# A change to a kernel

A Trainium2 kernel in raw Bass. Each change is traced through the code before it is run; then its result is given, and at the end why.

## The inputs

From the reference program:

~~~python
D_MODEL = 2048
BATCH = 1
SEQ = 256
DEPTH = 1
HEAD_DIM = 64
N_HEADS_SWA = 16
N_KV_SWA = 2
N_HEADS_FOX = 16
WINDOW = 128
BLOCK = 128
D_FF = 5632
CONV_WIDTH = 3
EPS = 1e-6
D_SWA = N_HEADS_SWA * HEAD_DIM
D_KV_SWA = N_KV_SWA * HEAD_DIM
D_FOX = N_HEADS_FOX * HEAD_DIM
D_MIX = D_SWA + D_FOX
D_IN = D_SWA + 2 * D_KV_SWA + 3 * D_FOX + N_HEADS_FOX
HEAD_DIM_2 = 128
DIL_PATTERNS = ((128, 1), (512, 4), (2048, 16))
A_HEADS_PER_GROUP = 4
A_HEADS = A_HEADS_PER_GROUP * len(DIL_PATTERNS)
A_OUT = A_HEADS_PER_GROUP * HEAD_DIM_2
B_HEADS = 8
B_WIDTH = B_HEADS * HEAD_DIM_2
MOBA_BLOCK = 256
MOBA_TOPK = 3
MOBA_CHUNK = 32
N_HEADS_TOTAL = A_HEADS + B_HEADS
N_BUCKETS = 32
MAX_DISTANCE = 2048
D_FF_2 = 4 * D_MODEL
SCALE = HEAD_DIM_2 ** -0.5
A_QKV = 3 * A_HEADS * HEAD_DIM_2
B_QKV = 3 * B_WIDTH
IN_WIDTH = A_QKV + B_QKV + 2 * D_MODEL
_drawn_inputs = setup_inputs
def setup_inputs(seed=0):
    out = dict(first_inputs(seed))
    for name, value in second_inputs(seed + 1).items():
        if name != "x":
            out[name + "_2"] = value
    return out
def setup_inputs(seed=0):
    import zlib
    import numpy as np
    out = dict(_drawn_inputs(seed))
    spreads = {}
    factors = {'conv_b': 3.313,
     'g_mix_2': 8.0,
     'q_norm_a_2': 8.0,
     'k_norm_a_2': 8.0,
     'q_norm_b_2': 8.0,
     'k_norm_b_2': 8.0,
     'g_mlp_2': 4.324}
    for name, (base, spread) in spreads.items():
        noise = np.random.default_rng([zlib.crc32(name.encode()), seed]).standard_normal(out[name].shape)
        drawn = base * np.exp(spread * noise) if base else spread * noise
        out[name] = __import__('jax').numpy.asarray(drawn.astype(out[name].dtype))
    for name, factor in factors.items():
        out[name] = (out[name] * factor).astype(out[name].dtype)
    return out
~~~

## The kernel

This version passes the check below. Parts that the changes do not touch are left out, as marked.

~~~python
from contextlib import ExitStack
import numpy as np
import concourse.bass as bass
from concourse import mybir
F32 = mybir.dt.float32
F32R = mybir.dt.float32r
ALU = mybir.AluOpType
ACT = mybir.ActivationFunctionType
AX = mybir.AxisListType
P = 128
T = 256
D = 2048
KT = D // P
# ... lines 14 to 37 left out
AHEAD = 3
WIDE = {"up1_0": 4, "up2_0": 3}
# ... lines 40 to 85 left out
class Stage:
    def __init__(self, name, iters, units, blocks, mtiles, prev):
# ... lines 88 to 103 left out
        self.wide = name in ("up1_0", "up2_0")
        self.scaled = {"pre": 3, "in1": 4, "mix2": 2}.get(name, 4 if name[:3] == "up2" else 0)
# ... lines 106 to 114 left out
    def splits(self, p):
        until = self.start[p] // self.blocks + AHEAD if p < self.nm - 1 else self.units - 1 + AHEAD
        before = self.start[p - 1] // self.blocks + AHEAD if p else AHEAD - 1
        return range(before + 1, until + 1)
def make_stages():
# ... lines 120 to 122 left out
    add("pre", 1, 3, 16, [16] * 3)
# ... lines 124 to 129 left out
    add("mix2", KT, 4, 11, [16, 16, 4, 8])
    add("out2", 4, 4, 16, [16] * 4)
# ... lines 132 to 135 left out
class Chain:
    def __init__(self, eng, sem, per, index):
        self.eng, self.sem, self.per, self.base, self.n = eng, sem, per, index * per, 0
    def __call__(self, ins):
        ins.then_inc(self.sem, 1)
        self.n += 1
        self.eng.wait_ge(self.sem, self.base + self.n)
    def end(self):
        assert self.n == self.per, (self.n, self.per)
def build(nc, dram, out):
    stages = make_stages()
    ST = {s.name: s for s in stages}
# ... lines 148 to 152 left out
    with ctx:
# ... lines 154 to 196 left out
        def IN2_SLOT(j):
            return (2 * (ST["in2"].rbase % RAW_SLOTS) + j) % 8
# ... lines 199 to 226 left out
        def par(name, k=0, n=1):
            o = PV[name]
            if isinstance(k, int):
# ... lines 230 to 251 left out
        nsq, nfold, nsum, nms, npow, nbc, ncopy = (
            sem(f"norm_{n}") for n in ("sq", "fold", "sum", "ms", "pow", "spread", "copied"))
# ... lines 254 to 258 left out
        z_c, lf_mm, lf_copy, c_mm, c_done = (sem(f"forget_{n}") for n in ("step", "turned", "copied", "summed", "ready"))
# ... lines 260 to 263 left out
            sem(f"head_norm_{n}") for n in ("sq", "turned", "ms", "pow", "done", "keys"))
        y_step, sqy, sqa, yg = sem("y_step"), sem("y_squared"), sem("squares_added"), sem("y_gained")
        u_scaled, conv_step, gelu_done, u_used, u_done = (
            sem(f"hidden_{n}") for n in ("scaled", "conv", "gelu", "product", "copied"))
        r_done = sem("relu_squared")
        sig_done, mix_c, mixed_done = sem("sigmoid_done"), sem("gated"), sem("mixed_done")
        x_added, res_dve, x_done = (sem(f"x_{n}") for n in ("added", "residual", "done"))
        stored = sem("stored")
        NORM_BEFORE = {"up1_0": (3,), "in2": (5,)}
        NORM_IN = {"pre": 0, "up1_0": 4, "in2": 6, "up2_0": 7}
        GAIN = {0: "pre_mix", 1: "pre_ffn", 2: "g_mix2", 4: "g_mlp2"}
        FILL = {"pre": 0, "up1_0": 1, "in2": 2, "out2": 3, "up2_0": 4}
        ACC_DONE = {0: (nfold, 5), 4: (nfold, 10), 6: (nfold, 15), 1: (o_acc, 15), 2: (o_acc, 16),
                    3: (sqa, KT - 1), 5: (sqa, 2 * (KT - 1)), 7: (sqa, 3 * (KT - 1))}
        FILL_IN = {3: (4, 2, 5), 5: (4, 2, 5)}
        ATTENTION_TILES = 16 + A_SLOTS + B_HEADS
        GROUP = {"A": (0, (0, 1, 2)), "3": (1, (3,)), "4": (2, (4,))}
        ST_NOW = [None, None, None, None]
        def tile_of(tensor, i):
            if isinstance(i, int):
                return tensor[:, i, :]
            return tensor[:, bass.ds(i, 1), :].rearrange("p a t -> p (a t)")
        SPLIT_LATER = ("mix2",)
# ... lines 287 to 293 stand in the diff
            return "after" if is_wide(st, it) and p == WIDE[st.name] - 1 or st.name == "pre" and p else "before"
        def input_of(st, p):
            on_a = st.name == "out1" or st.name[:3] in ("dn1", "up2") or (st.name == "mix2" and p >= 2)
            return aS if on_a else hS
        def is_wide(st, it):
            return st.wide and isinstance(it, int) and it == 0
        def accumulator(st, it, p):
            if st.name == "mix2" and p >= 2:
                return SB[p - 2]
            if st.name == "pre" and p == 2:
                return SB[2]
            if is_wide(st, it) and st.name == "up1_0":
                return (G[st.bank(0)], G[st.bank(1)], SB[2], SB[3])[p]
            if is_wide(st, it):
                return (G[st.bank(0)], SB[2], SB[3], G[st.bank(1)])[p]
            return G[st.bank(p)]
        RESIDUAL = ((0, 1), (1, 2), (2, 4), (4, 6), (6, 8), (8, 10), (10, 12), (12, 14), (14, 16))
        RES_STEPS = 2 * len(RESIDUAL)
        def residual_done(n, t):
            group = [t in range(a, b) for a, b in RESIDUAL].index(True)
            return res_dve, RES_STEPS * (n // 2 - 2) + 2 * group + 2
        def wait_x(eng, n, t):
            if n == 0 and t % 4 == 0:
                eng.wait_ge(x_in[t // 4], 16)
            elif n and t in [a for a, _ in RESIDUAL]:
                eng.wait_ge(*residual_done(n, t))
        def residual(eng, chain, a, b):
            tiles = slice(a, b)
            r = SB[1][:, 0:T].unsqueeze(1).to_broadcast([P, b - a, T])
            chain(eng.tensor_tensor(y[:, tiles, :], y[:, tiles, :], r, ALU.mult))
            chain(eng.tensor_tensor(x[:, tiles, :], x[:, tiles, :], y[:, tiles, :], ALU.add))
        COPIED = {n: i + 1 for i, n in enumerate((0, 1, 2, 4, 6, 7))}
        FOLD_BASE = {0: 0, 4: 5, 6: 10}
        def last_product(st, name, it):
            return name == "M3" and isinstance(it, int) and it == ST[st].iters - 1
        def product(eng, st, name, it):
# ... lines 330 to 333 left out
            eng.wait_ge(gelu_done, j + 1)
            eng.wait_ge(conv_step, 3 * (2 * j + 2))
            if last_product(st, name, it):
                eng.wait_ge(a_ready, 16 + j)
            eng.tensor_tensor(o, cv[p - 1], cv[p], ALU.mult).then_inc(u_used, 1)
            eng.wait_ge(u_used, j + 1)
            eng.tensor_copy(dst[:, 0:T], o).then_inc(u_done, 1)
            eng.wait_ge(u_done, j + 1)
            eng.tensor_tensor(dst[:, T:], o, dst[:, 0:T].bitcast(F32), ALU.subtract).then_inc(a_ready, 1)
        def fold(eng, n, first, last):
            for i in range(first, last):
                if i:
                    eng.wait_ge(nfold, FOLD_BASE[n] + i)
                if i < 3:
                    eng.wait_ge(nsq, 4 * (n // 2 - 1 if n else 0) + i + 2)
                    dst, src = y[:, 0:4, :], y[:, 4 * i + 4:4 * i + 8, :]
                else:
                    h = 2 if i == 3 else 1
                    dst, src = y[:, 0:h, :], y[:, h:2 * h, :]
                eng.tensor_tensor(dst, dst, src, ALU.add).then_inc(nfold, 1)
        STEPS = {
            "in1": [("P1", 1, 2), ("P2", 2, 2), ("P3", 3, 2),
                    ("S1", 0, 1), ("T0", 0, 1), ("E1", 0, 1), ("V", 1, 1), ("D1", 1, 1), ("O0", 1, 1),
                    ("R0", 1, 0), ("S0", 2, 0), ("T1", 2, 1), ("E0", 2, 0), ("D0", 3, 0), ("R1", 3, 0),
                    ("O1", 3, 1)],
        }
        CARRIED = {
            "out1": ("in1", {0: ("S1", "T0", "E1", "V"), 0.5: ("D1", "O0"), 1: ("sums1", "T1"), 1.5: ("spread1", "O1"),
                             2: ("sums2",), 2.5: ("spread2",)}),
            "mix2": ("in2", {0: ("Q4",), 0.5: ("R4", "T3"), 1: ("O3", "B4"), 1.5: ("S4", "D4"), 2: ("T4",), 2.5: ("O4",)})}
        for _n in [s.name for s in stages if s.name.startswith("up")]:
            STEPS[_n] = [("X0", 1, 0), ("X1", 2, 0), ("F0", 2, 0), ("X2", 3, 0), ("F1", 3, 0), ("G0", 3, 0),
                         ("X3", 0, 1), ("F2", 0, 1), ("M1", 0, 1), ("F3", 1, 1), ("G2", 1, 1), ("M3", 2, 1)
                         ] if _n[2] == "1" else [("F0", 2, 0), ("F1", 3, 0), ("F2", 0, 1), ("F3", 1, 1)]
        STEPS["out1"] = [("Y0", 3, 0), ("Y1", 5, 0), ("Y2", 7, 0), ("Y3", 1, 1)]
# ... lines 369 to 377 stand in the diff
                ST_NOW[engine] = source
# ... lines 379 to 385 stand in the diff
                for p in range(st.nm):
                    for name, pos, wrap in steps:
                        if pos == p and (wrap == 0 or (wrap == 1 and not first) or (wrap == 2 and first)):
                            step(name, it - 1 if wrap == 1 else it)
                    mtile(st, it, p, last)
            n = st.iters
            lo = 0
# ... lines 393 to 398 stand in the diff
                lo = 2
            elif wraps or n == 1 or st.name == "mix2":
                body(0, True, n == 1)
                lo = 1
            if n - 1 > lo:
                with eng.Fori(lo, n - 1) as it:
                    body(it, False, False)
            if n > 1:
                body(n - 1, False, True)
            for name, pos, wrap in sorted(steps, key=lambda s: s[1]):
                if wrap == 1 and not (carry and st.name == "in1"):
                    step(name, n - 1)
        block = ctx.enter_context(nc.Block())
        @block.sync
        def _(sp):
            def load(st, it, k, halves=(0, 1)):
                for half in halves:
                    h = st.piece(it, k, half)
                    slot = (st.rbase + 2 * k + half) % RAW_SLOTS
                    a, b = (0, st.half) if half == 0 else (st.half, st.blocks)
                    if not (isinstance(it, int) and h < RAW_SLOTS):
                        sp.wait_ge(lo_done, h - (RAW_SLOTS - 1))
                    row = it * st.units + k
                    src = dram[st.name]
                    src = src[row] if isinstance(row, int) else src[bass.ds(row, 1)].rearrange("a p c -> (a p) c")
                    sp.dma_start(raw[:, slot, 0:(b - a) * P], src[:, a * P:b * P]).then_inc(landed[slot], 16)
            def load_in2(it, k):
                st = ST["in2"]
# ... lines 427 to 451 left out
            for st in stages:
# ... lines 453 to 457 left out
                def one(it):
                    if st.name == "in2":
                        if it:
                            sp.wait_ge(bias_used, 5 * (it - 1) + 3)
                        load_bands(it, range(3))
                    for k in range(1 if st.name == "pre" else 0, st.units):
                        if st.name == "in2":
                            if k == 10:
                                if it:
                                    sp.wait_ge(bias_used, 5 * it)
                                load_bands(it, range(3, 5))
                            load_in2(it, k)
                        else:
                            load(st, it, k)
                if st.iters == 1 or st.name == "in2":
                    for i in range(st.iters):
                        one(i)
                    if st.name == "pre":
                        sp.dma_start(cs[:, m0:], cs_d[:, m0:]).then_inc(masks_in, 16)
                        sp.dma_start(tab[:, :], dram["tab"]).then_inc(masks_in, 16)
                else:
                    with sp.Fori(0, st.iters) as it:
                        one(it)
            for m in range(KT):
# ... lines 482 to 489 stand in the diff
            A_BASE[f"up1_{c}"] = n_a
            n_a += n
        A_BASE["in2"] = n_a
        n_a += A_SLOTS + B_HEADS
        for c in range(F2T // KT):
            A_BASE[f"up2_{c}"] = n_a
            n_a += KT
        last1, last2 = f"dn1_{len(CHUNKS1) - 1}", f"dn2_{F2T // KT - 1}"
        NORMS = [("x", D), (0, N_SWA * HD1), (1, N_FOX * HD1), (0, D), ("x", D), (0, D), ("x", D), (0, D)]
        def w0(v):
            return not isinstance(v, int) or v > 0
        @block.tensor
        def _(pe):
            def mm(o, w, m, start, stop):
                return pe.matmul(o, w, m, start=start, stop=stop, skip_group_check=False)
            def idle_work(n):
                for _ in range(n):
                    mm(SB[3][:, 0:T], ident, cs[:, 0:T], True, True)
            def wide_start(st):
                n = WIDE[st.name]
                together = TOGETHER if st.name == "up1_0" else KT
                pe.wait_ge(ev_done, st.g(0, 0) - (0 if st.name == "up1_0" else 1))
                for kk, p in [(kk, p) for kk in range(together) for p in range(n)] + [
                        (kk, p) for p in range(n) for kk in range(together, KT)]:
                    if p == 0:
                        pe.wait_ge(h_ready, KT * FILL[st.name] + kk + 1)
                    act = input_of(st, 0)[:, kk, :]
                    slot = (st.ubase + p) % W_SLOTS
                    if kk in (0, st.half):
                        pe.wait_ge(lo_done, st.piece(0, p, 0 if kk == 0 else 1) + 1)
                    bank = accumulator(st, 0, p)
                    h_w, l_w = (w[:, slot, kk * P:(kk + 1) * P] for w in (whi, wlo))
                    if kk < KT - 1:
                        one = mm(bank[:, :], h_w, act, kk == 0, False)
                        mm(bank[:, T:], l_w, act[:, 0:T], False, False)
                        if kk == 0 and p == 0 and st.name not in NORM_BEFORE:
# ... lines 526 to 531 left out
            def mtile(st, it, p, last):
# ... lines 533 to 535 left out
                    return
                carried(0, st, it, p, step)
                g = st.g(it, p)
                acc_bank = accumulator(st, it, p)
                X = input_of(st, p)
                first_block = {("out1", 1): 8, ("mix2", 3): A_SLOTS}.get((st.name, p % 2 if st.name == "out1" else p), 0)
                f = g - 1
                if st.name == "pre" and p == 2:
                    f = 0
                if st.name == "mix2":
                    f = g - 3 if not isinstance(it, int) or it else (f if p < 2 else 0)
                if st.name == "up1_0" and isinstance(it, int) and it == 1 and p < 2:
                    f = g - 3
                if st.name == "out2" and isinstance(it, int) and it == 0 and p < 2:
                    f = ST["out2"].g(0, 0) - 2
                if is_wide(st, it):
                    f = st.g(0, 0)
                if w0(f):
                    pe.wait_ge(ev_done, f)
                n = st.mtiles[p]
                spreads = st.name in NORM_IN and isinstance(it, int) and it == 0 and p == (3 if st.wide else 2)
                for kk in range(n):
                    if kk == n // 2:
# ... lines 559 to 566 stand in the diff
                        norm_spread(NORM_IN[st.name])
                    flat = st.start[p] + kk
                    k, within = flat // st.blocks, flat % st.blocks
                    slot = (st.ubase + k) % W_SLOTS
                    if within in (0, st.half):
                        pe.wait_ge(lo_done, st.piece(it, k, 0 if within == 0 else 1) + 1)
                    if p == 0 and st.name in FILL and FILL[st.name] is not None:
                        pe.wait_ge(h_ready, KT * FILL[st.name] + kk + 1)
                    if st.name[:2] == "dn" and p == 0:
                        pe.wait_ge(a_ready, A_BASE["up" + st.name[2:]] + kk + 1)
                    if kk == 0 and (st.name, p) in (("mix2", 2), ("mix2", 3)):
                        pe.wait_ge(a_ready, A_BASE["in2"] + A_SLOTS + B_HEADS - (2 if p == 2 else 0))
                    if st.name == "out1" and p < 2 and kk in (0, n - 1):
                        pe.wait_ge(a_ready, 14 if kk == 0 else 15 + p)
                    act = X[:, first_block + kk, :]
                    h_w, l_w = (w[:, slot, within * P:(within + 1) * P] for w in (whi, wlo))
                    if kk < n - 1:
                        one = mm(acc_bank[:, :], h_w, act, kk == 0, False)
                        mm(acc_bank[:, T:], l_w, act[:, 0:T], False, False)
                    else:
                        one = mm(acc_bank[:, T:], l_w, act[:, 0:T], False, False)
                        end = mm(acc_bank[:, :], h_w, act, False, True)
                        end.then_inc(mt_done, 1)
# ... lines 590 to 592 left out
            def in2_stage(st):
                for it in range(st.iters):
                    for s in range(HEADS_IT):
                        h = 5 * it + s
                        g = st.g(it, s)
                        for kk in range(KT):
                            if kk % 2 == 0:
                                for name, of in in2_due(it, s, kk // 2):
                                    if name == "norm6":
                                        norm_sums(6)
                                    elif name == "spread6":
                                        norm_spread(6)
                                    else:
                                        step(name, of)
                            u = KG * s + kk // KPG
                            slot = (st.ubase + u) % W_SLOTS
                            if kk % KPG == 0:
                                pe.wait_ge(lo_done, st.piece(it, u, 2) + 1)
                            if kk == 0:
                                pe.wait_ge(ev_done, g - 1 if h else g)
                            if h == 0:
                                pe.wait_ge(h_ready, KT * FILL["in2"] + kk + 1)
                            o = kk % KPG * 3 * P
                            h_w, l_w = (w[:, slot, o:o + 3 * P] for w in (whi, wlo))
                            for half in range(2):
                                acc_bank = in2_acc(h, half)[:, 0:3 * P]
                                x_h = hS[:, kk, half * P:(half + 1) * P]
                                x_l = hS[:, kk, T + half * P:T + (half + 1) * P]
                                one = mm(acc_bank, x_h, h_w, kk == 0, False)
                                mm(acc_bank, x_h, l_w, False, False)
                                end = mm(acc_bank, x_l, h_w, False, kk == KT - 1)
                                if half == 0 and kk % KPG == 0 and (h or kk):
                                    one.then_inc(unit_used, 1)
                        end.then_inc(mt_done, 1)
            def norm_sums(n):
# ... lines 628 to 646 left out
            def norm_spread(n):
# ... lines 648 to 657 left out
            def scores(b, it):
                q = 2 * it + b
                pe.wait_ge(ev_done, ST["in1"].g(it, 0 if b == 0 else 2) + 1)
# ... lines 661 to 677 left out
            def step(name, it):
                if name[:4] == "sums":
                    norm_sums(int(name[4]))
                elif name[:6] == "spread":
                    norm_spread(int(name[6]))
                elif name == "P1":
                    pe.wait_ge(rows_in_sb, 1)
                    pe.wait_ge(ev_done, ST["pre"].g(0, 1) + 1)
# ... lines 686 to 701 left out
                elif name == "V":
                    pe.wait_ge(ev_done, ST["in1"].g(it, 3) + 1)
# ... lines 704 to 727 left out
                elif name[0] == "B":
                    s = int(name[1])
                    h = 5 * it + s
                    pe.wait_ge(ev_done, ST["in2"].g(it, s) + 1)
# ... lines 732 to 768 left out
            for st in stages:
                for n in NORM_BEFORE.get(st.name, ()):
                    norm_sums(n)
                    norm_spread(n)
# ... lines 773 to 779 left out
                else:
                    run_stage(pe, st, step, mtile)
        @block.scalar
        def _(act):
            def split(st, it, k, halves=(0, 1)):
                slot = (st.ubase + k) % W_SLOTS
                u = st.u(it, k)
                if w0(u - W_SLOTS + 1) and not (isinstance(it, int) and u < W_SLOTS):
# ... lines 788 to 803 left out
            def splits(st, it, p, last):
                for v in st.splits(p):
                    if v < st.units:
                        split(st, it, v)
                    elif not last:
                        split(st, it + 1, v - st.units)
                    elif st.next:
                        split(st.next, 0, v - st.units)
            def in2_stage(st):
                for it in range(st.iters):
                    for s in range(HEADS_IT):
                        for q in range(POINTS):
                            for name, of in in2_due(it, s, q):
                                if name == "spread6":
                                    spread(6)
                                elif name != "norm6":
                                    step(name, of)
                            if q % 2 == 0 and (it, s, q) != (0, 0, 0):
                                look_ahead(st, it, KG * s + q // 2)
            def look_ahead(st, it, k):
                k += AHEAD
                if k < st.units:
                    split(st, it, k)
                elif it < st.iters - 1:
# ... lines 828 to 844 stand in the diff
                act.wait_ge(mt_done, g + 1)
                if w0(g - 1):
# ... lines 847 to 855 stand in the diff
                    act.activation(sq2[:, :], sq2[:, :], ACT.Exp).then_inc(z_c, 1)
                    act.wait_ge(z_c, 3)
                    act.activation(sq2[:, :], sq2[:, :], ACT.Ln, bias=1.0).then_inc(z_c, 1)
                if st.name == "mix2" and p < 2:
                    act.wait_ge(ev_done, g + 1)
                    act.activation(og[:, p, :], og[:, p, :], ACT.Sigmoid).then_inc(sig_done, 1)
            def exps(slots, nms_):
                for s, m in zip(slots, nms_):
                    for n, cols in ((0, slice(0, P)), (1, slice(P, P + T))):
                        end = act.activation(probs[s][:, cols], probs[s][:, cols], ACT.Exp, bias=nm[:, m, n:n + 1],
                                             accum_out=den[:, s, n:n + 1])
                return end
            def scales(slots, nms_):
                for s, m in zip(slots, nms_):
                    for n, cols in ((0, slice(0, P)), (1, slice(P, P + T))):
                        end = act.activation(probs[s][:, cols], probs[s][:, cols], ACT.Copy, scale=rden[:, m, n:n + 1])
                return end
            def step(name, it):
                if name[:6] == "spread":
                    spread(int(name[6]))
                elif name[0] == "Y":
                    stage = ST_NOW[1]
                    m = it * 4 + int(name[1])
                    i = m + KT * {"out1": 0, last1: 1, "out2": 2}[stage]
                    if stage == "out2":
# ... lines 881 to 883 left out
                    added = i - {"out1": 0, last1: 1, "out2": 2}[stage]
                    if w0(added):
                        act.wait_ge(sqa, added)
                    act.activation(sq2[:, :], tile_of(x if stage == "out2" else y, m), ACT.Square).then_inc(sqy, 1)
                    if stage != "out2":
# ... lines 889 to 932 left out
                elif name[0] == "Q":
                    s = int(name[1])
                    h = 5 * it + s
                    act.wait_ge(mt_done, ST["in2"].g(it, s) + 1)
# ... lines 937 to 967 left out
            def spread(n):
                src, _ = NORMS[n]
                act.wait_ge(nbc, n + 1)
                act.activation(rsb[:, src if n in (1, 2) else 0, :], SB[1][:, 0:T], ACT.Copy).then_inc(ncopy, 1)
# ... lines 972 to 983 left out
                        leading(j)
                    squares(0)
                    squares(1)
                    split(stages[0], 0, 1)
                    squares(2)
                    squares(3)
                    split(stages[0], 0, 2)
                else:
                    for j in range(4):
                        leading(j)
                        squares(j)
            def fill_mixed(tiles):
                for t in tiles:
                    act.wait_ge(mixed_done, t + 1)
                    act.activation(hS[:, t, 0:T], y[:, t, :], ACT.Copy).then_inc(h_hi, 1)
            act.wait_ge(half_set, 1)
            act.activation(warm[:, :], nhalf[:, 0:1], ACT.Copy)
            for st in stages:
                if st.name in ("up1_0", "in2"):
                    split(st, 0, AHEAD)
                if st.name in ("pre", "up1_0", "in2"):
                    fill_x(FILL[st.name], NORM_IN[st.name])
# ... lines 1006 to 1012 stand in the diff
                                   SB[4][0:A_HEADS + B_HEADS, 0:N_DIST], ACT.Copy).then_inc(rows_in_sb, 1)
                ST_NOW[1] = st.name
# ... lines 1015 to 1021 stand in the diff
                slot = (st.ubase + k) % W_SLOTS
                if st.name == "in2":
                    h_w, l_w = (w[:, slot, 0:3 * KPG * P].rearrange("p (k c n) -> p k c n", k=KPG, c=3) for w in (whi, wlo))
                    for part in range(3):
                        j = st.piece(it, k, part) - st.pbase
                        dve.wait_ge(hi_done, st.piece(it, k, part) + 1)
                        dve.tensor_tensor(l_w[:, :, part, :], raw8[:, IN2_SLOT(j), :].rearrange("p (k n) -> p k n", k=KPG),
                                          h_w[:, :, part, :].bitcast(F32), ALU.subtract).then_inc(lo_done, 1)
                    return
                for half in halves:
                    h0 = st.rbase + 2 * k + half
                    a, b = (0, st.half) if half == 0 else (st.half, st.blocks)
                    dve.wait_ge(hi_done, st.piece(it, k, half) + 1)
                    dve.tensor_tensor(wlo[:, slot, a * P:b * P], raw[:, h0 % RAW_SLOTS, 0:(b - a) * P],
                                      whi[:, slot, a * P:b * P].bitcast(F32), ALU.subtract).then_inc(lo_done, 1)
            def splits(st, it, p, last):
                for v in st.splits(p):
                    if v < st.units:
                        split(st, it, v)
                    elif not last:
                        split(st, it + 1, v - st.units)
                    elif st.next:
                        split(st.next, 0, v - st.units)
            def in2_stage(st):
                for it in range(st.iters):
                    for s in range(HEADS_IT):
                        for q in range(POINTS):
                            for name, of in in2_due(it, s, q):
                                if name not in ("norm6", "spread6"):
                                    step(name, of)
                            if (it, s, q) == (0, 0, 7):
                                norm(6)
                            if q % 2 == 0 and (it, s, q) not in ((0, 0, 0), (0, 0, 2), (0, 0, 4)):
                                look_ahead(st, it, KG * s + q // 2)
            def look_ahead(st, it, k):
                k += AHEAD
                if k < st.units:
                    split(st, it, k)
                elif it < st.iters - 1:
                    split(st, it + 1, k - st.units)
                else:
                    split(st.next, 0, k - st.units)
            def mtile(st, it, p, last):
                if st.name != "out1" or p == 0:
# ... lines 1066 to 1072 stand in the diff
                    carried(2, st, it, p + 1, step)
                if first and p == 0:
                    if st.name != "up1_0":
                        norm(NORM_IN[st.name])
                        splits(st, it, 0 if st.name == "pre" else 1, last)
                if st.name == "mix2" and last and p in EARLY_TILES:
                    dve.wait_ge(mt_done, st.g(it, 1) + 1)
                    fill_mixed(EARLY_TILES[p])
# ... lines 1081 to 1091 stand in the diff
                A = accumulator(st, it, p)[:, 0:T]
                B = tmp[:, st.bank(p), :]
                dve.wait_ge(tmp_done, g + 1)
                def add_to(dest):
                    dve.tensor_tensor(dest, A, B, ALU.add).then_inc(ev_done, 1)
                def times_rms(dest):
                    if st.name in NORM_IN and isinstance(it, int) and it == 0 and p == 0:
                        dve.wait_ge(ncopy, COPIED[NORM_IN[st.name]])
                    dve.wait_ge(summed, it * st.scaled + (st.sbase + p + 1))
                    dve.tensor_tensor(dest, dest, rsb[:, 0, :], ALU.mult).then_inc(ev_done, 1)
                def scaled_to(dest):
                    dve.tensor_tensor(dest, A, B, ALU.add).then_inc(summed, 1)
                    times_rms(dest)
                def self_wait():
                    dve.wait_ge(ev_done, g + 1)
                name = st.name
                if name == "pre":
                    if p < 2:
                        scaled_to((k_swa, vT[:, :])[p])
                    else:
                        z, lf = sq[:, 0:T], sq[:, T:2 * T]
                        scaled_to(z)
# ... lines 1114 to 1128 left out
                elif name == "out1":
# ... lines 1130 to 1135 left out
                    if isinstance(it, int) and it == 0 and p < 2:
# ... lines 1137 to 1156 left out
                elif name == "mix2":
# ... lines 1158 to 1169 left out
                elif name == "out2" or name[:3] == "dn2":
# ... lines 1171 to 1186 left out
            def step(name, it):
# ... lines 1188 to 1203 left out
                elif st == "in1" and name == "R0":
                    for half in range(2):
                        o = CS["slope"] + 8 * half
                        col = cs[:, o + it:o + it + 1] if isinstance(it, int) else cs[:, bass.ds(it + o, 1)]
# ... lines 1208 to 1210 left out
                elif st == "in1" and name == "R1":
                    o = CS["pick"]
                    col = cs[:, o + it:o + it + 1] if isinstance(it, int) else cs[:, bass.ds(it + o, 1)]
                    if isinstance(it, int) and it == 0:
                        dve.wait_ge(c_done, 1)
                    dve.tensor_scalar(r_fox, b_fox, col, None, ALU.mult).then_inc(pos_done, 1)
                elif st == "in1" and name[0] == "S":
# ... lines 1218 to 1228 left out
                    for s in (2 * b, 2 * b + 1):
                        if b == 0:
                            k = 8 * s + it
                            ns = nsink[:, k:k + 1] if isinstance(k, int) else nsink[:, bass.ds(k, 1)]
# ... lines 1233 to 1265 left out
                elif name[0] == "F" and st[:3] == "up1":
                    p = int(name[1])
                    c0 = int(st[4])
                    first = 2 * sum(CHUNKS1[:c0])
                    i = first + it * 4 + p
                    c = Chain(dve, conv_step, 3, i)
                    def w(k):
                        return par("conv", (it * 4 + (first + p)) * 4 + k)
# ... lines 1274 to 1292 left out
                elif st == "in2" and name[0] == "R":
# ... lines 1294 to 1298 left out
                    dve.wait_ge(tmp_done, ST["in2"].g(it, s) + 1)
# ... lines 1300 to 1379 left out
            def fill_mixed(tiles):
                for t in tiles:
                    dve.wait_ge(h_hi, KT * FILL["out2"] + t + 1)
                    dve.tensor_tensor(hS[:, t, T:], y[:, t, :], hS[:, t, 0:T].bitcast(F32), ALU.subtract).then_inc(h_ready, 1)
# ... lines 1384 to 1388 left out
            dve.wait_ge(prep, 1)
            n_memset = 1
            for st in stages:
                for n in NORM_BEFORE.get(st.name, ()):
                    norm(n)
                    split(st, 0, AHEAD)
                if st.name == "in1":
                    dve.wait_ge(masks_in, 32)
                if st.name in ("pre", "up1_0", "in2"):
                    n = NORM_IN[st.name]
                    fill_x(FILL[st.name], n)
                    if st.name == "pre":
                        split(st, 0, 1)
                        split(st, 0, 2)
                    if st.name == "in2":
                        look_ahead(st, 0, 1)
                        look_ahead(st, 0, 2)
                    if st.name == "up1_0":
                        fold(dve, n, 0, 3)
                        split(st, 0, AHEAD + 1)
                    else:
                        fold(dve, n, 0, 5)
# ... lines 1411 to 1417 stand in the diff
                    dve.wait_ge(nsum, {last1: 4, "out2": 6}[st.name])
                    n_memset += 1
                    dve.memset(acc[:, 0, :], 0.0).then_inc(prep, 1)
                    dve.wait_ge(prep, n_memset)
                if st.name == "up1_0":
                    for i in range(4):
                        end = dve.memset(ub[i][:, 0:2], 0.0)
                    n_memset += 1
                    end.then_inc(prep, 1)
                    dve.wait_ge(prep, n_memset)
                ST_NOW[2] = st.name
# ... lines 1429 to 1435 stand in the diff
            pool.wait_ge(half_set, 1)
            def mtile(st, it, p, last):
                pass
            def power(n):
                pool.wait_ge(nms, n + 1)
                pool.tensor_tensor(rs[:, 0:2], ms[:, 0:2], nhalf[:, 0:2], ALU.pow).then_inc(npow, 1)
            def step(name, it):
                st = ST_NOW[3]
                if name[0] == "Y":
                    before = {"out1": 0, last1: 1, "out2": 2}[st]
                    if isinstance(it, int) and it == 3 and name == "Y3":
                        return
                    i = it * 4 + (int(name[1]) + KT * before)
                    pool.wait_ge(sqy, i + 1)
                    if w0(i - before):
                        pool.wait_ge(sqa, i - before)
                    pool.tensor_tensor(acc[:, 0, :], acc[:, 0, :], sq2[:, :], ALU.add).then_inc(sqa, 1)
                elif name[0] == "X":
                    p = int(name[1])
                    first = 2 * sum(CHUNKS1[:int(st[4])])
                    i = first + it * 4 + p
                    if isinstance(i, int) and i == 0:
                        pool.wait_ge(ncopy, COPIED[NORM_IN["up1_0"]])
                    pool.wait_ge(ev_done, ST[st].g(it, p) + 1)
# ... lines 1460 to 1466 left out
            for st in stages:
                for n in (1, 2) if st.name == "out1" else NORM_BEFORE.get(st.name, ()):
                    power(n)
                if st.name in NORM_IN:
                    n = NORM_IN[st.name]
# ... lines 1472 to 1477 left out
                elif st.name in ("out1", last1, "out2") or st.name[:3] == "up1":
                    run_stage(pool, st, step, mtile, carry=False)
# ... lines 1480 to 1530 left out
def lay_out(a):
# ... lines 1532 to 1541 left out
    d = {"pre": as_units([w_in[:, o_k:o_v], w_in[:, o_v:o_qf], gate_cols], 16)}
# ... lines 1543 to 1560 left out
    d["mix2"] = as_units([w for m in range(KT) for w in (
        cols(w2[:, o_ga:], m), cols(w2[:, o_gb:], m), cols(wa, m), cols(wb, m))], 11)
    w_out2, w_up2, w_down2 = (np.asarray(a[n]) for n in ("w_out_2", "w_up_2", "w_down_2"))
    d["out2"] = as_units([cols(w_out2, m) for m in range(KT)], 16)
# ... lines 1565 to 1595 left out
~~~

## The check

Each version is built for the chip and then run in the instruction-level simulator with its race detector on. The run must end, and the outputs must be finite and agree with the reference within bounds. A version can fail by a data race, a semaphore race, a deadlock, NaN or inf, wrong values, a read of memory that it has not written, or a refusal by the build. The simulator fills memory that was never written with NaN and refuses most reads of bytes that still belong to an earlier tile.

## Change 1, to the kernel above

~~~diff
--- before.py
+++ after.py
@@ -287,7 +287,7 @@
         def splits_when(st, it, p, last):
             if last and (p == st.nm - 1 and st.name in SPLIT_LATER or p == 2 and st.name == "mix2"):
                 return "later"
-            if isinstance(it, int) and it == 0 and (st.name, p) == ("out2", 0):
+            if isinstance(it, int) and (st.name, it, p) in (("out2", 0, 0), ("up1_0", 1, 0)):
                 return "after"
             if isinstance(it, int) and it == 0 and (st.name, p) in (("out1", 0), ("out1", 1), ("out1", 2), ("mix2", 2)):
                 return "later" if (st.name, p) == ("out1", 0) else "after"
@@ -369,9 +369,9 @@
         STEPS[f"dn1_{len(CHUNKS1) - 1}"] = [("Y0", 2, 0), ("Y1", 3, 0), ("Y2", 3, 0), ("Y3", 1, 1)]
         STEPS["out2"] = [(a + s, p, w) for s, p, w in (("0", 2, 0), ("1", 3, 0), ("2", 0, 1), ("3", 1, 1)) for a in "YH"]
         UP_FIRST = ((),
-                    ("X0@0", "X1@0", "X2@0", "X3@0", "F0@0"),
-                    ("F1@0", "F2@0", "G0@0", "M1@0", "X0@1"),
-                    ("F3@0", "G2@0", "M3@0", "X1@1", "F0@1", "X2@1", "F1@1", "G0@1"))
+                    ("X0@0", "X1@0", "X2@0", "X3@0", "F0@0", "F1@0"),
+                    ("X0@1", "F2@0", "G0@0", "M1@0"),
+                    ("X1@1", "F3@0", "G2@0", "F0@1", "X2@1", "M3@0", "F1@1", "G0@1"))
         def carried(engine, st, it, pos, step):
             if st.name in CARRIED and isinstance(it, int) and it == 0:
                 source, steps = CARRIED[st.name]
@@ -379,7 +379,7 @@
                 for name in steps.get(pos, ()):
                     step(name, ST[source].iters - 1)
                 ST_NOW[engine] = st.name
-        def run_stage(eng, st, step, mtile, carry=True):
+        def run_stage(eng, st, step, mtile, carry=True, ahead=None):
             steps = STEPS.get(st.name, [])
             wraps = any(w == 1 for _, _, w in steps)
             def body(it, first, last):
@@ -393,6 +393,8 @@
             if st.name == "up1_0":
                 for it in range(2):
                     for p in range(st.nm):
+                        if ahead and it:
+                            ahead(st, it, p, False)
                         for name in UP_FIRST[p] if it else ():
                             step(name[:2], int(name[3]))
                         mtile(st, it, p, False)
@@ -482,8 +484,8 @@
                 sp.wait_ge(x_done, m + 1)
                 sp.dma_start(out_d[:, m, :], x[:, m, :]).then_inc(stored, 16)
             sp.wait_ge(stored, 16 * KT)
-        EARLY_TILES = {2: range(0, 10), 3: range(10, 14)}
-        LAST_TILES = range(14, KT)
+        EARLY_TILES = {2: range(0, 10), 3: range(10, 15)}
+        LAST_TILES = range(15, KT)
         A_BASE = {"in1": 0}
         n_a = 2 * 8
         for c, n in enumerate(CHUNKS1):
@@ -559,8 +561,8 @@
                         carried(0, st, it, p + 0.5, step)
                     if st.name == "pre" and p == 2 and kk == 8:
                         norm_sums(NORM_IN["pre"])
-                    if st.name == "up1_0" and isinstance(it, int) and it == 1 and (p, kk) in ((0, 4), (1, 1)):
-                        (norm_sums if p == 0 else norm_spread)(NORM_IN[st.name])
+                    if st.name == "up1_0" and isinstance(it, int) and it == 1 and (p, kk) in ((0, 6), (0, 13)):
+                        (norm_sums if kk == 6 else norm_spread)(NORM_IN[st.name])
                     if spreads and st.name == "up2_0" and kk == 0:
                         norm_sums(NORM_IN[st.name])
                     if spreads and st.name != "up1_0" and kk == (4 if st.wide else 13):
@@ -828,17 +830,20 @@
                     split(st, it + 1, k - st.units)
                 else:
                     split(st.next, 0, k - st.units)
+            def ahead(st, it, p, last):
+                if splits_when(st, it, p, last) == "before":
+                    splits(st, it, p, last)
             def mtile(st, it, p, last):
+                if st.name == "up1_0" and isinstance(it, int) and it == 1 and p == 0:
+                    spread(NORM_IN[st.name])
                 carried(1, st, it, p, step)
                 when = splits_when(st, it, p, last)
-                if when == "before" and not (st.name == "up1_0" and isinstance(it, int) and it == 0 and p == 0):
+                if when == "before" and not (st.name == "up1_0" and isinstance(it, int) and (it == 0 and p == 0 or it == 1)):
                     splits(st, it, p, last)
                 carried(1, st, it, p + 0.5, step)
-                if st.name == "up1_0" and isinstance(it, int) and it == 1 and p == 1:
-                    spread(NORM_IN[st.name])
                 if st.name in NORM_IN and st.name != "up1_0" and isinstance(it, int) and it == 0 and p == (1 if st.wide else 2):
                     spread(NORM_IN[st.name])
-                if st.name == "mix2" and last and p in EARLY_TILES:
+                if st.name == "mix2" and last and p == 2:
                     act.wait_ge(mt_done, st.g(it, 1) + 1)
                     fill_mixed(EARLY_TILES[p])
                 g = st.g(it, p)
@@ -847,9 +852,13 @@
                     act.wait_ge(ev_done, g - 1)
                 scale = HD1 ** -0.5 if st.name == "in1" and p < 2 else 1.0
                 act.activation(tmp[:, st.bank(p), :], accumulator(st, it, p)[:, T:], ACT.Copy, scale=scale).then_inc(tmp_done, 1)
+                if st.name == "mix2" and last and p == 3:
+                    fill_mixed(EARLY_TILES[p])
                 if when == "after":
                     if (st.name, p) == ("out1", 1):
                         splits(st, it, 0, last)
+                    if (st.name, p) == ("out2", 0):
+                        splits(ST["mix2"], KT - 1, 3, True)
                     splits(st, it, p, last)
                 if st.name == "pre" and p == 2:
                     act.wait_ge(z_c, 2)
@@ -1006,7 +1015,6 @@
                 if st.name == "out2":
                     fill_mixed(LAST_TILES)
                     splits(ST["mix2"], KT - 1, 2, True)
-                    splits(ST["mix2"], KT - 1, 3, True)
                 if st.name == "in1":
                     act.wait_ge(rows_ps, 1)
                     act.activation(bias5[0:A_HEADS + B_HEADS, :, :].rearrange("h a b -> h (a b)")[:, 0:N_DIST],
@@ -1015,7 +1023,7 @@
                 if st.name == "in2":
                     in2_stage(st)
                 else:
-                    run_stage(act, st, step, mtile)
+                    run_stage(act, st, step, mtile, ahead=ahead)
         @block.vector
         def _(dve):
             def split(st, it, k, halves=(0, 1)):
@@ -1066,7 +1074,7 @@
                     carried(2, st, it, p, step)
                 when = splits_when(st, it, p, last)
                 first = st.name in NORM_IN and isinstance(it, int) and it == 0
-                if when == "before" and not (first and (p == 1 or p == 0 and st.name in ("pre", "up1_0", "in2"))):
+                if when == "before" and not (st.name == "up1_0" and isinstance(it, int) and it == 1) and not (first and (p == 1 or p == 0 and st.name in ("pre", "up1_0", "in2"))):
                     splits(st, it, p, last)
                 carried(2, st, it, p + 0.5, step)
                 if st.name == "out1":
@@ -1081,11 +1089,15 @@
                 read_out(st, it, p)
                 if st.name == "up1_0" and first and p == 1:
                     fold(dve, NORM_IN[st.name], 3, 5)
-                if st.name == "up1_0" and first and p == 3:
                     norm(NORM_IN[st.name])
                 if when == "after":
                     if (st.name, p) == ("out1", 1):
                         splits(st, it, 0, last)
+                    if (st.name, p) == ("out2", 0):
+                        splits(ST["mix2"], KT - 1, 3, True)
+                    splits(st, it, p, last)
+            def ahead(st, it, p, last):
+                if splits_when(st, it, p, last) == "before":
                     splits(st, it, p, last)
             def read_out(st, it, p):
                 g = st.g(it, p)
@@ -1411,7 +1423,6 @@
                 if st.name == "out2":
                     fill_mixed(LAST_TILES)
                     splits(ST["mix2"], KT - 1, 2, True)
-                    splits(ST["mix2"], KT - 1, 3, True)
                 if st.name == "out1":
                     n_memset += 1
                 if st.name in (last1, "out2"):
@@ -1429,7 +1440,7 @@
                 if st.name == "in2":
                     in2_stage(st)
                 else:
-                    run_stage(dve, st, step, mtile)
+                    run_stage(dve, st, step, mtile, ahead=ahead)
         @block.gpsimd
         def _(pool):
             pool.memset(nhalf[:, :], -0.5).then_inc(half_set, 1)
~~~

### Trace

1. The diff in order.
- `splits_when`: ("up1_0", 1, 0) becomes "after".
- `UP_FIRST`: F1@0 moves to p=1. X0@1 precedes F2@0 at p=2. M3@0 follows X2@1 at p=3.
- `run_stage`: new `ahead` callback, called before the steps of up1_0 it=1.
- `EARLY_TILES[3]` becomes 10..14 and `LAST_TILES` becomes 15.
- Tensor engine: `norm_sums(4)` at (it 1, p 0, kk 6), `norm_spread(4)` at (1, 0, kk 13).
- Scalar: `spread(4)` at the head of mtile (1,0); the up1_0 it=1 splits of p=1..3 leave `mtile`; mixed tiles for p=3 are filled after the tmp copy; the mix2 p=3 split moves behind out2 (0,0).
- Vector: `norm(4)` right after `fold(...,3,5)` at (0,1); the same split moves.

2. Which weight units does up1_0 split, and when? Its tiles behave as 16 blocks and 4 units, AHEAD=3. `splits(0)` is range(3,4), unit 3; `splits(1)` unit 4; `splits(2)` unit 5; `splits(3)` has until=3+3 and before=2+3, unit 6. At it=0, unit 4 on Vector comes from `split(st, 0, AHEAD + 1)`, and unit 6 goes "after" because p == WIDE-1 = 3. At it=1: p=0 gives unit 7, p=1 unit 8, p=2 unit 9, p=3 unit 10.

3. Is a unit of it=1 lost or doubled? For p=0 `ahead` sees "after" and does nothing; the `when == "after"` block then calls `splits` on both engines: unit 7 once. For p=1..3 `ahead` sees "before" and splits, while `mtile` skips on both engines: Scalar by `it == 0 and p == 0 or it == 1`, Vector by its new first clause. The order 5, 6, 7, 8, 9, 10 is the same on both engines, so `hi_done` and `lo_done` counts keep their meaning.

4. Can Vector's earlier `norm(4)` hang? It follows `read_out(0,1)` and needs the sums from tensor tile (1,0), kk 6. That tile waits `ev_done` with f = g-3 = g(0,0)+1, satisfied by the first read-out. It needs `lo_done` of unit 4, split on Vector before the stage and on Scalar at mtile (0,1), and h_ready 16·1+kk+1, filled before. `ACC_DONE[4]` is (nfold, 10), which the fold just before supplies. Nothing printed in that chain needs read-outs (0,2) or (0,3). The body of `norm_sums` is left out. Its output must avoid SB[2], because pre p=2 accumulates there while `norm_sums(0)` runs at kk 8; so a wait for a read-out of SB[2] has no visible reason.

5. Is the tensor engine's kk 13 wait safe? `norm_spread` depends on the power step, fed by Vector's norm. Vector enters norm after read-out (0,1), and kk 6 precedes kk 13 on the tensor queue. Between them kk 8 needs the second half of unit 4, already split. Scalar's copy for (0,3) waits ev_done ≥ g(0,3)-1 = g(0,1)+1, given before norm. No cycle.

6. Scalar's `spread(4)` waits nbc ≥ 5 at the head of mtile (1,0). The tensor engine reaches kk 13 without unit 7 and without the tmp copy of (1,0). Scalar's unit 5 and 6 splits are already behind it. Unit 7, now after the copy, is first needed by tile (1,3); units 5 and 6 serve (1,1) and (1,2). X0@0 waits `ncopy` 4 on the pool queue and comes at p=1, after this spread in the dependency order. Closed.

7. Can a look-ahead split wait for a tile not yet possible? Unit 10 at (1,3) reuses a slot whose owner is at latest tile (1,2) if the ring has four slots or more. Tile (1,2) needs ev_done ≥ g(1,1), the read-out of (1,0), issued earlier on Vector. Unit 9 reuses a slot whose owner is at latest tile (1,1), whose f is g(0,1)+1. Unit 8 reuses a slot whose owner is at latest (1,0). All precede.

8. Does the new step order break counters or buffers? F order is F0, F1, F2, F3, F0@1, F1@1, matching `Chain` bases 3·i. G order is G0, G2, G0@1. X order is X0..X3, X0@1, X1@1, X2@1. M1@0 precedes M3@0, so `u_used` counts j in order. M1@0 reads cv[0], cv[1] before F0@1 is issued; M3@0 reads cv[2], cv[3], untouched by F0@1 and F1@1. F0 ahead of M3 is also the order `STEPS` gives at p=2. X2@1 waits ev_done g(1,2)+1, issued in mtile (1,2), and follows F2@0 in the step order. The guards inside X and F are left out; every producer they could name is issued earlier.

9. Mixed tiles. Last mix2 iteration, p=3: Scalar copies tmp of (15,3), then fills 10..14, waiting mixed_done up to 15, which is tile 14 of iteration 14. Vector's p=3 block waits h_hi = 48+15 = 63 before its own read-out of (15,3). Does that form a circle? Scalar's copy needs `mt_done` of (15,3) and ev_done ≥ g-1, the read-out of (15,1). Tile (15,3) needs f = g-3 and weight unit 3, split at (15,0) since `splits(0)` is unit 3 there too. Vector passed (15,2) already. No circle, provided tile 14 is mixed in its own iteration; the producing lines are left out, though tile 13 under the old range and the name per tile agree.

10. Is hS free for the p=3 fills without the Scalar wait? The p=2 branch on the same queue waited mt_done g(15,1)+1, and tiles p ≥ 2 read aS. Order of h_hi stays 0..9, 10..14, 15 on both engines.

11. Moved mix2 split: starts 0, 16, 32, 36 over 11 blocks. `splits(3)` has before 32//11+3 = 5 and until 6: out2 unit 2. `splits(2)` gives out2 unit 1, and `splits(1)` unit 0. Tile out2 (0,0) needs unit 0 and (0,1) unit 1, both ready. After (0,0) come unit 2, then unit 3 by `splits(out2,0,0)`, on both engines in that order. Tile (0,2) needs unit 2 and waits `lo_done`. The sync loads remain in piece order.

12. PSUM: `norm_spread` writes SB[1]; tiles (1,0) and (1,1) use G banks and the wide tiles the G banks, SB[2] and SB[3]. The earlier reader, the residual of norm 3, is finished before the last tiles of x are squared for norm 4. Scalar reads SB[1] after nbc. The Trainium skill raises collisions per bank and quadrant; no other engine access to that bank is introduced.

13. Forecast: no fault follows from the printed lines. The riskiest new ordering is Vector blocking in `norm(4)` before read-outs (0,2) and (0,3); it is closed by `f = g - 3` for up1_0 it=1 and the pre-split of unit 4. The remaining doubt is a hidden wait in `norm_sums` or in the mixed step.

Verdict before the run: it passes the check (chance of passing: 80 in 100).

### Result

The version passed the check. It also gave the right result on a Trainium2 chip.

## Why change 1 passed

A near version deadlocked:

~~~text
DeadlockException: Deadlock detected!
simulate(): machine quiescent with 14 timeline(s) still parked — deadlock:
  Core 0: ACT waits for DVE, DVE waits for ACT.
  The program has branches, so an instruction said to be still to come may never run.
  Core 0: ACT is stuck at I-13402 (Activation, kernel.py:938): hidden_conv (Sem189) is 9 and must be >= 15. DVE I-17912 (TensorScalarPtr, kernel.py:1287) would add 1, but comes 2 instructions after I-17908, where DVE is stuck; 110 more instructions would add to it.
  Core 0: DVE is st
~~~

From that version to this one:

~~~diff
--- before.py
+++ after.py
@@ -831,4 +831,7 @@
                 else:
                     split(st.next, 0, k - st.units)
+            def ahead(st, it, p, last):
+                if splits_when(st, it, p, last) == "before":
+                    splits(st, it, p, last)
             def mtile(st, it, p, last):
                 if st.name == "up1_0" and isinstance(it, int) and it == 1 and p == 0:
@@ -836,5 +839,5 @@
                 carried(1, st, it, p, step)
                 when = splits_when(st, it, p, last)
-                if when == "before" and not (st.name == "up1_0" and isinstance(it, int) and it == 0 and p == 0):
+                if when == "before" and not (st.name == "up1_0" and isinstance(it, int) and (it == 0 and p == 0 or it == 1)):
                     splits(st, it, p, last)
                 carried(1, st, it, p + 0.5, step)
@@ -1021,5 +1024,5 @@
                     in2_stage(st)
                 else:
-                    run_stage(act, st, step, mtile)
+                    run_stage(act, st, step, mtile, ahead=ahead)
         @block.vector
         def _(dve):
~~~

The rule comes from the code. ACT produces a unit's high half (`hi_done`), Vector waits for it (`dve.wait_ge(hi_done, st.piece(it, k, half) + 1)`), and Vector's `F` steps feed ACT's `G` steps. Splits and steps must therefore be ordered compatibly on both queues.

The tight place is up1_0, it=1, p=3, with steps "F3@0", "F0@1", "G0@1". `if ahead and it: ahead(st, it, p, False)` puts unit 10's split before them. Here both engines receive `ahead=ahead`, so ACT produces unit 10 before it blocks in G0@1.

In the near version only Vector had it. ACT called `run_stage(act, st, step, mtile)` and split inside `mtile`, after the steps. The message fits. ACT needs `hidden_conv` ≥ 15, which is 3·5, the end of F0@1 (i=4). The value 9 is F0, F1 and F2 of it=0. Vector is stuck at I-17908. The instruction that would add 1, I-17912, comes two instructions later and is likely F3@0's first. The two halves of unit 10's split fit that gap. The message is cut before it names Vector's wait, so `hi_done` is likely, not shown.

ACT's changed `mtile` condition also keeps `mtile` from splitting the same units again; no run shows that fault.

The trace in hindsight. The forecast was right. Step 3 decided most of it: both engines use `ahead` for p=1..3, skip in `mtile`, and keep the order 5 to 10. Steps 7 and 8 never paired ACT's G0@1 (`conv_step` 15) with Vector's wait for unit 10, the cycle that the near version hit. Step 13 placed the greatest risk in `norm(4)` instead. Steps 4, 8, 9 and 12 leaned on left-out lines: the `norm_sums` body, the guards inside X and F, the production of tile 14, and the SB[1] readers. Step 7 assumed four or more slots. The simulator result settles the doubts over `norm_sums` and tile 14 for the check, and the chip run also gave the right result.

To carry over. When weight splits move ahead of pipeline steps on one engine, check that the partner engine's matching split also precedes any step that waits on the first engine's later work. Compare the two queues iteration by iteration.
